# Scheduling of the first expert batch's transposed one-hot masks and of the gather work in the MoE phase

A Trainium2 kernel in Tile, reviewed for correctness before it was run.

## The reference

~~~python
import math
import jax, jax.numpy as jnp
from jax import lax
import numpy as np
D_MODEL = 1024
BATCH = 1
SEQ = 256
DEPTH = 2
LRU_WIDTH = D_MODEL // 2
LRU_HEADS = 8
LRU_HEAD_DIM = LRU_WIDTH // LRU_HEADS
CONV_WIDTH = 4
LRU_C = 8.0
RWKV_WIDTH = D_MODEL // 2
RWKV_HEAD_DIM = 64
RWKV_HEADS = RWKV_WIDTH // RWKV_HEAD_DIM
DECAY_LORA = 64
AAA_LORA = 64
GATE_LORA = 128
RWKV_IN = 3 * RWKV_WIDTH + DECAY_LORA + AAA_LORA + GATE_LORA
EVEN_IN = 2 * LRU_WIDTH + RWKV_IN
GN_EPS = 64e-5
DIFF_HEAD_DIM = 64
DIFF_HEADS = D_MODEL // (2 * DIFF_HEAD_DIM)
DIFF_V_DIM = 2 * DIFF_HEAD_DIM
QKV_DIM = 2 * DIFF_HEADS * 2 * DIFF_HEAD_DIM + DIFF_HEADS * DIFF_V_DIM
ROPE_DIM = DIFF_HEAD_DIM // 4
ROPE_THETA = 500000.0
Q_BLOCK = 128
FFN_DIM = 2816
N_EXPERTS = 8
TOP_K = 2
EXPERT_DIM = 3584
RMS_EPS = 1e-6
kernel_name = 'hybrid_rglru_rwkv7_diffattn_moe'
F32 = jnp.float32
def rms_norm(x, g, eps=RMS_EPS):
    xf = x.astype(F32)
    y = xf * lax.rsqrt(jnp.mean(jnp.square(xf), axis=-1, keepdims=True) + eps)
    return (y * g.astype(F32)).astype(x.dtype)
def token_shift(x):
    return jnp.pad(x, ((0, 0), (1, 0), (0, 0)))[:, :-1]
def swiglu(x, wg, wu, wd):
    return (jax.nn.silu(x @ wg) * (x @ wu)) @ wd
def causal_dwconv(x, w, b):
    y = lax.conv_general_dilated(x, w[:, None, :].astype(x.dtype), window_strides=(1,),
                                 padding=[(CONV_WIDTH - 1, 0)],
                                 dimension_numbers=('NWC', 'WIO', 'NWC'),
                                 feature_group_count=x.shape[-1])
    return y + b
def rg_lru(x, wa, ba, wx, bx, lam):
    B, T, _ = x.shape
    xf = x.astype(F32)
    xh = xf.reshape(B, T, LRU_HEADS, LRU_HEAD_DIM)
    gate_a = jnp.einsum('bthi,hij->bthj', xh, wa.astype(F32)).reshape(B, T, LRU_WIDTH) + ba
    gate_x = jnp.einsum('bthi,hij->bthj', xh, wx.astype(F32)).reshape(B, T, LRU_WIDTH) + bx
    log_a = -LRU_C * jax.nn.sigmoid(gate_a) * jax.nn.softplus(-lam.astype(F32))
    a = jnp.exp(log_a)
    u = jnp.sqrt(-jnp.expm1(2.0 * log_a)) * jax.nn.sigmoid(gate_x) * xf
    def combine(l, r):
        return (l[0] * r[0], r[0] * l[1] + r[1])
    _, h = lax.associative_scan(combine, (a, u), axis=1)
    return h.astype(x.dtype)
def rwkv7_scan(r, w, k, v, kk, a):
    B, T, H, N = r.shape
    def step(S, inp):
        r_t, w_t, k_t, v_t, kk_t, a_t = inp
        sa = jnp.einsum('bhvk,bhk->bhv', S, -kk_t)
        S = S * w_t[:, :, None, :] + sa[..., None] * (kk_t * a_t)[:, :, None, :] \
            + v_t[..., None] * k_t[:, :, None, :]
        o = jnp.einsum('bhvk,bhk->bhv', S, r_t)
        return S, o
    xs = tuple(jnp.moveaxis(t, 1, 0) for t in (r, w, k, v, kk, a))
    S0 = jnp.zeros((B, H, N, N), F32)
    _, o = lax.scan(step, S0, xs)
    return jnp.moveaxis(o, 0, 1)
def rwkv7_mixer(p, mu, w0, w2, a0, a2, g2, k_k, k_a, r_k, gn_w, gn_b):
    B, T, _ = p.shape
    pf = p.astype(F32)
    ps = pf + (token_shift(pf) - pf) * mu
    idx = np.cumsum([RWKV_WIDTH, RWKV_WIDTH, RWKV_WIDTH, DECAY_LORA, AAA_LORA]).tolist()
    r, k, v, xw, xa, xg = jnp.split(ps, idx, axis=-1)
    wlog = -jax.nn.softplus(-(w0 + jnp.tanh(xw) @ w2)) - 0.5
    decay = jnp.exp(-jnp.exp(wlog))
    a = jax.nn.sigmoid(a0 + xa @ a2)
    g = jax.nn.sigmoid(xg) @ g2
    def hs(t):
        return t.reshape(B, T, RWKV_HEADS, RWKV_HEAD_DIM)
    kk = hs(k * k_k)
    kk = kk / jnp.maximum(jnp.linalg.norm(kk, axis=-1, keepdims=True), 1e-12)
    k = k * (1.0 + (a - 1.0) * k_a)
    rh, kh, vh = hs(r), hs(k), hs(v)
    o = rwkv7_scan(rh, hs(decay), kh, vh, kk, hs(a))
    mean = jnp.mean(o, axis=-1, keepdims=True)
    var = jnp.mean(jnp.square(o - mean), axis=-1, keepdims=True)
    on = ((o - mean) * lax.rsqrt(var + GN_EPS)).reshape(B, T, RWKV_WIDTH) * gn_w + gn_b
    bonus = (jnp.sum(rh * kh * r_k, axis=-1, keepdims=True) * vh).reshape(B, T, RWKV_WIDTH)
    return (on + bonus) * g
def even_mixer(xn, w_in, conv_w, conv_b, gate_a_w, gate_a_b, gate_x_w, gate_x_b, lru_lambda,
               shift_mu, w0, w2, a0, a2, g2, k_k, k_a, r_k, gn_w, gn_b, w_out):
    proj = xn @ w_in
    lru_x, lru_g, rw = jnp.split(proj, [LRU_WIDTH, 2 * LRU_WIDTH], axis=-1)
    h = rg_lru(causal_dwconv(lru_x, conv_w, conv_b), gate_a_w, gate_a_b, gate_x_w, gate_x_b, lru_lambda)
    y_lru = jax.nn.gelu(lru_g) * h
    y_rwkv = rwkv7_mixer(rw, shift_mu, w0, w2, a0, a2, g2, k_k, k_a, r_k, gn_w, gn_b)
    y = jnp.concatenate([y_lru, y_rwkv.astype(y_lru.dtype)], axis=-1)
    return y @ w_out
def partial_rope(x, positions):
    half = ROPE_DIM // 2
    inv_freq = ROPE_THETA ** (-jnp.arange(0, ROPE_DIM, 2, dtype=F32) / ROPE_DIM)
    ang = positions.astype(F32)[:, :, None] * inv_freq
    cos = jnp.cos(ang)[:, :, None, None, :]
    sin = jnp.sin(ang)[:, :, None, None, :]
    xf = x.astype(F32)
    x1 = xf[..., :half]
    x2 = xf[..., half:ROPE_DIM]
    out = jnp.concatenate([x1 * cos - x2 * sin, x2 * cos + x1 * sin, xf[..., ROPE_DIM:]], axis=-1)
    return out.astype(x.dtype)
def diff_attention(xn, positions, w_qkv, q_norm, k_norm, lq1, lk1, lq2, lk2, subln, w_o, lambda_init):
    B, T, _ = xn.shape
    qkv = xn @ w_qkv
    qd = DIFF_HEADS * 2 * DIFF_HEAD_DIM
    q, k, v = jnp.split(qkv, [qd, 2 * qd], axis=-1)
    q = q.reshape(B, T, DIFF_HEADS, 2, DIFF_HEAD_DIM)
    k = k.reshape(B, T, DIFF_HEADS, 2, DIFF_HEAD_DIM)
    v = v.reshape(B, T, DIFF_HEADS, DIFF_V_DIM).astype(F32)
    q = partial_rope(rms_norm(q, q_norm), positions)
    k = partial_rope(rms_norm(k, k_norm), positions)
    lam = jnp.exp(jnp.sum(lq1.astype(F32) * lk1.astype(F32))) \
        - jnp.exp(jnp.sum(lq2.astype(F32) * lk2.astype(F32))) + lambda_init
    n_blk = T // Q_BLOCK
    qb = jnp.moveaxis(q.reshape(B, n_blk, Q_BLOCK, DIFF_HEADS, 2, DIFF_HEAD_DIM), 1, 0)
    kpos = jnp.arange(T)
    scale = DIFF_HEAD_DIM ** -0.5
    def block(args):
        q_blk, bi = args
        s = jnp.einsum('bqhcd,bkhcd->bhcqk', q_blk, k, preferred_element_type=F32) * scale
        qpos = bi * Q_BLOCK + jnp.arange(Q_BLOCK)
        s = jnp.where(kpos[None, :] <= qpos[:, None], s, -jnp.inf)
        p = jax.nn.softmax(s, axis=-1)
        attn = p[:, :, 0] - lam * p[:, :, 1]
        return jnp.einsum('bhqk,bkhe->bqhe', attn, v)
    o = lax.map(block, (qb, jnp.arange(n_blk)))
    o = jnp.moveaxis(o, 0, 1).reshape(B, T, DIFF_HEADS, DIFF_V_DIM)
    o = rms_norm(o, subln) * (1.0 - lambda_init)
    return o.reshape(B, T, DIFF_HEADS * DIFF_V_DIM).astype(xn.dtype) @ w_o
def moe_swiglu(xn, router, wg, wu, wd):
    B, T, D = xn.shape
    xt = xn.reshape(B * T, D)
    logits = (xt @ router).astype(F32)
    topv, topi = lax.top_k(logits, TOP_K)
    gates = jax.nn.softmax(topv, axis=-1)
    combine = jnp.sum(jax.nn.one_hot(topi, N_EXPERTS, dtype=F32) * gates[..., None], axis=1)
    y = jnp.zeros((B * T, D), F32)
    for e in range(N_EXPERTS):
        y = y + combine[:, e:e + 1] * swiglu(xt, wg[e], wu[e], wd[e]).astype(F32)
    return y.reshape(B, T, D).astype(xn.dtype)
def setup_inputs(seed: int = 0) -> dict:
    key = jax.random.key(seed)
    keys = jax.random.split(key, 64)
    counter = [0]
    def nk():
        kk = keys[counter[0]]
        counter[0] += 1
        return kk
    def nrm(shape, scale):
        return jax.random.normal(nk(), shape, F32) * scale
    def gain(shape):
        return 1.0 + nrm(shape, 0.02)
    ne = (DEPTH + 1) // 2
    no = DEPTH // 2
    D = D_MODEL
    x = jax.random.normal(nk(), (BATCH, SEQ, D), F32)
    positions = jnp.broadcast_to(jnp.arange(SEQ, dtype=jnp.int32), (BATCH, SEQ))
    u = jax.random.uniform(nk(), (ne, LRU_WIDTH), F32, 0.9, 0.999)
    s = u ** (1.0 / LRU_C)
    return {
        'x': x,
        'positions': positions,
        'e_ln_mix': gain((ne, D)),
        'e_w_in': nrm((ne, D, EVEN_IN), D ** -0.5),
        'e_conv_w': nrm((ne, CONV_WIDTH, LRU_WIDTH), CONV_WIDTH ** -0.5),
        'e_conv_b': nrm((ne, LRU_WIDTH), 0.01),
        'e_gate_a_w': nrm((ne, LRU_HEADS, LRU_HEAD_DIM, LRU_HEAD_DIM), LRU_HEAD_DIM ** -0.5),
        'e_gate_a_b': nrm((ne, LRU_WIDTH), 0.01),
        'e_gate_x_w': nrm((ne, LRU_HEADS, LRU_HEAD_DIM, LRU_HEAD_DIM), LRU_HEAD_DIM ** -0.5),
        'e_gate_x_b': nrm((ne, LRU_WIDTH), 0.01),
        'e_lru_lambda': jnp.log(s) - jnp.log1p(-s),
        'e_shift_mu': jax.random.uniform(nk(), (ne, RWKV_IN), F32),
        'e_w0': jax.random.uniform(nk(), (ne, RWKV_WIDTH), F32, -6.0, 1.0),
        'e_w2': nrm((ne, DECAY_LORA, RWKV_WIDTH), 0.1),
        'e_a0': nrm((ne, RWKV_WIDTH), 0.1),
        'e_a2': nrm((ne, AAA_LORA, RWKV_WIDTH), 0.1),
        'e_g2': nrm((ne, GATE_LORA, RWKV_WIDTH), GATE_LORA ** -0.5),
        'e_k_k': 0.85 + nrm((ne, RWKV_WIDTH), 0.02),
        'e_k_a': gain((ne, RWKV_WIDTH)),
        'e_r_k': nrm((ne, RWKV_HEADS, RWKV_HEAD_DIM), 0.1),
        'e_gn_w': gain((ne, RWKV_WIDTH)),
        'e_gn_b': nrm((ne, RWKV_WIDTH), 0.01),
        'e_w_out': nrm((ne, D, D), D ** -0.5),
        'e_ln_ffn': gain((ne, D)),
        'e_ffn_gate': nrm((ne, D, FFN_DIM), D ** -0.5),
        'e_ffn_up': nrm((ne, D, FFN_DIM), D ** -0.5),
        'e_ffn_down': nrm((ne, FFN_DIM, D), FFN_DIM ** -0.5),
        'o_ln_mix': gain((no, D)),
        'o_w_qkv': nrm((no, D, QKV_DIM), D ** -0.5),
        'o_q_norm': gain((no, DIFF_HEAD_DIM)),
        'o_k_norm': gain((no, DIFF_HEAD_DIM)),
        'o_lambda_q1': nrm((no, DIFF_HEAD_DIM), 0.1),
        'o_lambda_k1': nrm((no, DIFF_HEAD_DIM), 0.1),
        'o_lambda_q2': nrm((no, DIFF_HEAD_DIM), 0.1),
        'o_lambda_k2': nrm((no, DIFF_HEAD_DIM), 0.1),
        'o_subln': gain((no, DIFF_V_DIM)),
        'o_w_o': nrm((no, DIFF_HEADS * DIFF_V_DIM, D), D ** -0.5),
        'o_ln_ffn': gain((no, D)),
        'o_router': nrm((no, D, N_EXPERTS), D ** -0.5),
        'o_moe_gate': nrm((no, N_EXPERTS, D, EXPERT_DIM), D ** -0.5),
        'o_moe_up': nrm((no, N_EXPERTS, D, EXPERT_DIM), D ** -0.5),
        'o_moe_down': nrm((no, N_EXPERTS, EXPERT_DIM, D), EXPERT_DIM ** -0.5),
    }
def reference(x, positions, e_ln_mix, e_w_in, e_conv_w, e_conv_b, e_gate_a_w, e_gate_a_b,
              e_gate_x_w, e_gate_x_b, e_lru_lambda, e_shift_mu, e_w0, e_w2, e_a0, e_a2, e_g2,
              e_k_k, e_k_a, e_r_k, e_gn_w, e_gn_b, e_w_out, e_ln_ffn, e_ffn_gate, e_ffn_up,
              e_ffn_down, o_ln_mix, o_w_qkv, o_q_norm, o_k_norm, o_lambda_q1, o_lambda_k1,
              o_lambda_q2, o_lambda_k2, o_subln, o_w_o, o_ln_ffn, o_router, o_moe_gate,
              o_moe_up, o_moe_down):
    for i in range(DEPTH):
        j = i // 2
        if i % 2 == 0:
            h = rms_norm(x, e_ln_mix[j])
            x = x + even_mixer(h, e_w_in[j], e_conv_w[j], e_conv_b[j], e_gate_a_w[j], e_gate_a_b[j],
                               e_gate_x_w[j], e_gate_x_b[j], e_lru_lambda[j], e_shift_mu[j], e_w0[j],
                               e_w2[j], e_a0[j], e_a2[j], e_g2[j], e_k_k[j], e_k_a[j], e_r_k[j],
                               e_gn_w[j], e_gn_b[j], e_w_out[j])
            h = rms_norm(x, e_ln_ffn[j])
            x = x + swiglu(h, e_ffn_gate[j], e_ffn_up[j], e_ffn_down[j])
        else:
            lambda_init = 0.8 - 0.6 * math.exp(-0.3 * i)
            h = rms_norm(x, o_ln_mix[j])
            x = x + diff_attention(h, positions, o_w_qkv[j], o_q_norm[j], o_k_norm[j],
                                   o_lambda_q1[j], o_lambda_k1[j], o_lambda_q2[j], o_lambda_k2[j],
                                   o_subln[j], o_w_o[j], lambda_init)
            h = rms_norm(x, o_ln_ffn[j])
            x = x + moe_swiglu(h, o_router[j], o_moe_gate[j], o_moe_up[j], o_moe_down[j])
    return x
_drawn_inputs = setup_inputs
def setup_inputs(seed=0):
    import zlib
    import numpy as np
    out = dict(_drawn_inputs(seed))
    spreads = {}
    factors = {'e_gate_a_b': 53.718,
     'e_gate_x_b': 32.103,
     'e_k_k': 5.002,
     'e_k_a': 2.866,
     'e_gn_w': 3.786,
     'e_gn_b': 10.359,
     'o_k_norm': 3.207,
     'o_lambda_q1': 2.721,
     'o_subln': 10.871,
     'o_ln_ffn': 3.951}
    for name, (base, spread) in spreads.items():
        noise = np.random.default_rng([zlib.crc32(name.encode()), seed]).standard_normal(out[name].shape)
        drawn = base * np.exp(spread * noise) if base else spread * noise
        out[name] = __import__('jax').numpy.asarray(drawn.astype(out[name].dtype))
    for name, factor in factors.items():
        out[name] = (out[name] * factor).astype(out[name].dtype)
    return out
~~~

## The kernel before

This version passed the check below.

Parts that the change does not touch are left out, as marked.

~~~python
import itertools
import math
from contextlib import ExitStack
import numpy as np
import concourse.bass as bass
import concourse.bacc as bacc
import concourse.tile as tile
from concourse import mybir
from concourse.bass_utils import run_bass_kernel_spmd
F32 = mybir.dt.float32
F32R = mybir.dt.float32r
I32 = mybir.dt.int32
U8 = mybir.dt.uint8
AF = mybir.ActivationFunctionType
ALU = mybir.AluOpType
AX = mybir.AxisListType
PSUM = bass.MemoryType.PSUM
D = 1024
T = 256
NE = 8
FFN = 2816
ED = 3584
LAMBDA_INIT = 0.8 - 0.6 * math.exp(-0.3)
RMS_EPS = 1e-6
GN_EPS = 64e-5
C_DECAY = math.exp(-0.5)
NEG = -1.0e30
CAP = 96
CAPS = (96, 96, 96, 96, 96, 64, 64, 64)
BATCHES = ((0,), (5, 1), (2, 6), (3, 4), (7,))
UNITS = (256, 256, 256, 128)
NR3 = 2
PC = {}
# ... lines 34 to 39 left out
NPC = _n
CF = {"ident": (0, 128), "blk2": (128, 2), "iota8": (130, 8), "freq": (138, 8), "su": (146, 128),
      "ones": (274, 128), "blk": (402, 128), "iota": (530, 128), "caus": (658, 256), "id32": (914, 32)}
NCF = 946
NCF0 = 146
LEVELS = (1, 2, 4, 8, 16)
NCI = 256 + 32 * len(LEVELS)
# ... lines 47 to 73 left out
PLAN = "hhhhhhhhhhhhhhhhhhhhhhhhaahhhhhhaahaahhaaahhhhahhhbbbahhabhhhhhhbhaa0hb0h0h0hhhhfbhcbbfhfbfb0fhfcfhfchhhhb0ffffhhchbcb1111hcfcc1fgchhfffchf1hhccgcgg1hdgdf0ddddggfddgdfc2222gg2dd22ddd333ggff333f3ggggooooonoooN"
PLAN2 = "qqqqqqqqqQQQkkkQQqkqkqqQQ0QQQ0QQqQ1QQQQ1QK0v22QqqkKqqqqQk13KvKv2vvvVKK3vv4w45K3vV654VwyyxyozoV75V6vwVxV67VV7xVzozo"
K_ORDER = (0, 2, 1, 3, 4, 6, 5, 7)
NWARM = 8
def body(tc, I, out, stop=None):
    nc = tc.nc
    V, S, G, PE = nc.vector, nc.scalar, nc.gpsimd, nc.tensor
    with ExitStack() as ctx:
        def pool(st, name, bufs, **k):
            return st.enter_context(tc.tile_pool(name=name, bufs=bufs, reuse_waits="tile", **k))
# ... lines 84 to 87 left out
        xr = resid.tile([128, 2, D], F32, name="x")
        for t in range(2):
            nc.sync.dma_start(xr[:, t, :], I["x"][:, t, :])
        cf = consts.tile([128, NCF], F32, name="cf")
        pc = consts.tile([128, NPC], F32, name="pc")
        ci = consts.tile([128, NCI], U8, name="ci")
# ... lines 94 to 97 left out
        def P(name, i=None):
            a, w = PC[name]
            return pc[:, a:a + w] if i is None else pc[:, a + i:a + i + 1]
        ident = C("ident")
        def split(hi, lo, src, E=V):
# ... lines 103 to 106 left out
        def load(src, n=2048):
            pl, tag = raws[nraw[0] % len(raws)]
            raw = pl.tile([128, 2048], F32, name="raw", tag=tag)
# ... lines 110 to 112 left out
        def hi_lo():
            pl = wps[nw[0] % len(wps)]
            nw[0] += 1
            w = pl.tile([128, 2, 1024], F32R, name="w")
# ... lines 117 to 146 left out
        def rsqrt_steps(pl, x, n, name):
            y = pl.tile([128, n], I32, name=name + "y")
            t = pl.tile([128, n], F32, name=name + "t")
# ... lines 150 to 167 left out
        def x_part(hT, ps, tag, h, gain, ks=None):
            for k in (range(4 * h, 4 * h + 4, 2) if ks is None else ks):
                p = ps.tile([128, 2, T], F32, name=tag)
# ... lines 171 to 223 left out
        def new_hT():
            return (hTp.tile([128, 8, T], F32R, name="hThi"), hTp.tile([128, 8, T], F32R, name="hTlo"))
        ssp = pool(ctx, "ssp", 2)
        with ExitStack() as st:
# ... lines 228 to 233 left out
            dp = one.tile([128, 72], F32, name="dp")
# ... lines 235 to 245 left out
            raw0 = raws[0][0].tile([128, 2048], F32, name="raw")
# ... lines 247 to 251 left out
            with tc.tile_pool(name="m_n", bufs=1) as tp:
                ss = ssp.tile([128, 2, 2], F32, name="ss")
                junk = tp.tile([128, 2, 512], F32, name="junk")
                xn = tp.tile([128, 2, D], F32, name="xn")
# ... lines 256 to 267 left out
                p = psw.tile([128, 128], F32, name="pw")
# ... lines 269 to 281 left out
                pk = [(psc if k % 2 else pse).tile([128, 2, T], F32, name="pc" if k % 2 else "pe") for k in range(4)]
# ... lines 283 to 306 left out
            def proj(i):
# ... lines 308 to 310 left out
                p = psw.tile([128, T], F32, name="pw")
# ... lines 312 to 320 left out
            lora = one.tile([128, 3, 512], F32, name="lora")
            nc.sync.dma_start(lora, I["lora"])
            nc.sync.dma_start(cf[:, NCF0:], I["cf"][:, NCF0:])
            with tc.tile_pool(name="m_ci", bufs=1) as tp:
                ci32 = tp.tile([128, NCI], I32, name="ci32")
# ... lines 326 to 332 left out
            zero = one.tile([128, 128], F32, name="zero")
# ... lines 334 to 342 left out
            for i in range(4):
                t_ = ab.tile([128, 2, 2, 2, 2, 128], F32, name=f"AB{i}")
                G.memset(t_, 0.0)
                ABs.append(t_)
                t_ = ab.tile([128, 4, 128], F32, name=f"G{i}")
                G.memset(t_, 0.0)
                Gs.append(t_)
            for i in range(2):
                t_ = ab.tile([128, len(LEVELS), 4, 32], F32, name=f"X{i}")
# ... lines 352 to 354 left out
                t_ = ab.tile([64, 4, 64], F32, name=f"R64{i}")
# ... lines 356 to 371 left out
            wa = one.tile([128, T], F32, name="wa")
            xg = one.tile([128, T], F32, name="xg")
            def low_rank():
                p = [psw.tile([128, T], F32, name="pw") for _ in range(2)]
# ... lines 376 to 391 left out
            gw = one.tile([128, 2, 4, 128], F32, name="gw")
            yT = (one.tile([128, 8, T], F32R, name="yThi"), one.tile([128, 8, T], F32R, name="yTlo"))
            osb = one.tile([128, 2, 8, 64], F32, name="osb")
            mask = ci[:, 0:256][:, None, :].to_broadcast([128, 2, 256])
            st_ = [{} for _ in range(4)]
            def elem(hp):
                d = st_[hp]
                cs = slice(hp * 128, (hp + 1) * 128)
                k0 = wk.tile([128, T], F32, name="k0")
                shifted(k0, (yield from proj(2 + 3 * hp)), 6 + hp)
                r0 = wk.tile([128, T], F32, name="r0")
                shifted(r0, (yield from proj(3 + 3 * hp)), 2 + hp)
                v0 = wk.tile([128, T], F32, name="v0")
                shifted(v0, (yield from proj(4 + 3 * hp)), 10 + hp)
                pd = pse.tile([128, 2, T], F32, name="pe")
                mm(pd[:, 0, :], lora[:, 0, cs], wa)
                mm(pd[:, 1, :], lora[:, 1, cs], wa)
                ta = wk.tile([128, T], F32, name="ta", bufs=1)
                w = wk.tile([128, T], F32, name="tmp")
# ... lines 411 to 414 left out
                Wc = wk.tile([128, 2, 129], F32, name="Wc", bufs=1)
                Wi = wk.tile([128, 2, 128], F32, name="Wi", bufs=1)
                mid = wk.tile([128, 3], F32, name="mid", bufs=4)
# ... lines 418 to 426 left out
                sq = wk.tile([128, T], F32, name="tmp")
                S.activation(sq, k0, AF.Square, scale=P("k_k", hp))
                pn = pse.tile([128, 2, T], F32, name="pe")
# ... lines 430 to 432 left out
                kss = wk.tile([128, 4], F32, name="kss")
                V.tensor_scalar(kss, pn[:, 0, 0:4], 1e-24, None, op0=ALU.max)
                rn = rsqrt(wk, kss, 4, "kn")
                rnb = wk.tile([128, 4, 64], F32, name="rnb", bufs=1)
                S.activation(rnb, rn[:, :, None].to_broadcast([128, 4, 64]), AF.Copy)
                pn = pse.tile([128, 2, T], F32, name="pe")
# ... lines 439 to 441 left out
                kk = wk.tile([128, 2, 128], F32, name="kk", bufs=1)
# ... lines 443 to 445 left out
                ar = wk.tile([128, 2, 2, 128], F32, name="ar", bufs=4)
                V.scalar_tensor_tensor(ar[:, 0], kk, -1.0, Wc[:, :, 0:128], op0=ALU.mult, op1=ALU.mult)
                V.tensor_tensor(ar[:, 1], r0.rearrange("p (a b) -> p a b", a=2), Wc[:, :, 1:], op=ALU.mult)
                bw = wk.tile([128, 2, 128], F32, name="bw")
# ... lines 450 to 452 left out
                tk = wk.tile([128, T], F32, name="tmp")
                S.activation(tk, ta, AF.Identity, scale=kah[:, hp:hp + 1], bias=okah[:, hp:hp + 1])
                V.tensor_tensor(k0, k0, tk, op=ALU.mult)
                kw = wk.tile([128, 2, 128], F32, name="kw")
                V.tensor_tensor(kw, k0.rearrange("p (a b) -> p a b", a=2), Wi, op=ALU.mult)
                yield
                qb = wk.tile([128, T], F32, name="tmp")
                V.scalar_tensor_tensor(qb, r0, P("r_k", hp), k0, op0=ALU.mult, op1=ALU.mult)
                pb = pse.tile([128, 2, T], F32, name="pe")
                mm(pb[:, 0, :], C("blk"), qb)
                b_ = one.tile([128, T], F32, name=f"bon{hp}")
# ... lines 464 to 466 left out
            def ptile(hp):
                return psi[hp % 2].tile([128, 4, 128], F32, name="pi")
            def ctile():
                return psc.tile([128, 4, 128], F32, name="pc")
            def scores(hp):
                d = st_[hp]
                bw, kw, ar, v0 = d["bw"], d["kw"], d["ar"], d["v0"]
                AB = ABs[hp]
# ... lines 475 to 487 left out
                tok = ab.tile([128, 4, 128], F32, name="tok", bufs=4)
# ... lines 489 to 491 left out
            def inverse(hp):
# ... lines 493 to 505 left out
                R = None
                for n in range(nl):
                    Xp = blocks_mm(lambda c, b: AT(c, b, b), lambda c, b: id32[b] if n == 0 else R[b, c, :])
                    om = ci[:, 256 + 32 * n:288 + 32 * n][:, None, :].to_broadcast([128, 4, 32])
                    X = Xs[q][:, n]
# ... lines 511 to 514 left out
                    else:
                        Rp = blocks_mm(lambda c, b: Gm[b, c, :], lambda c, b: X[b, c, :])
                        R = wk.tile([128, 4, 32], F32, name=f"R{q}", bufs=1)
                        S.activation(R, Rp, AF.Copy)
                    Gm = wk.tile([128, 4, 32], F32, name=f"Gm{q}", bufs=1)
# ... lines 520 to 529 left out
                X = wk.tile([128, 4, 32], F32, name=f"R{q}", bufs=1)
# ... lines 531 to 546 left out
                X = wk.tile([128, 4, 64], F32, name=f"X64{q}", bufs=1)
# ... lines 548 to 554 left out
            def chain(hp):
                d = st_[hp]
                AB = ABs[hp]
                tok, ar, mid, Gf = d["tok"], d["ar"], d["mid"], Gs[hp]
                Sb = None
                for t in range(2):
# ... lines 561 to 567 left out
                    xs = wk.tile([128, 128], F32, name="xs", bufs=4)
# ... lines 569 to 574 left out
                    sa = wk.tile([128, 128], F32, name="sa", bufs=4)
# ... lines 576 to 578 left out
                    if t == 0:
                        mm(px[:, 2, :], tok[:, 3, :], vt, True, False)
                        mm(px[:, 2, :], tok[:, 2, :], sa, False, True)
                        Sb = wk.tile([128, 128], F32, name="Sb")
# ... lines 583 to 597 left out
            def gnorm(hp):
                o4 = osb[:, :, 2 * hp:2 * hp + 4, :]
                st8 = wk.tile([128, 2, 2, 4], F32, name="gst")
# ... lines 601 to 603 left out
                o2 = wk.tile([128, 2, 4, 64], F32, name="o2", bufs=1)
# ... lines 605 to 611 left out
                pg = pse.tile([128, 2, T], F32, name="pe")
# ... lines 613 to 616 left out
                pu = pse.tile([128, 2, T], F32, name="pe")
                for q in range(2):
                    mm(pu[:, q, :], lora[:, 2, (hp + q) * 128:(hp + q + 1) * 128], xg)
                for q in range(2):
                    hq = hp + q
                    y_ = wk.tile([128, T], F32, name="tmp")
# ... lines 623 to 626 left out
            hv_ = one.tile([128, 4, T], F32, name="hv")
            def lru(j):
                xc = wk.tile([128, T], F32, name="xc", bufs=1)
                tav = wk.tile([128, T], F32, name="tav", bufs=1)
                txv = wk.tile([128, T], F32, name="txv", bufs=1)
                av = wk.tile([128, T], F32, name="av", bufs=1)
# ... lines 633 to 638 left out
                pgt = psw.tile([128, 2, T], F32, name="pw")
# ... lines 640 to 645 left out
                a2 = wk.tile([128, T], F32, name="tmp2")
# ... lines 647 to 654 left out
            def lru_gate(*js):
              for j in js:
                p = yield from proj(18 + j)
                g2 = wk.tile([128, T], F32, name="tmp2")
# ... lines 659 to 667 left out
            ss1 = ssp.tile([128, 2, 2], F32, name="ss")
            def out_half(kh):
                for h in range(2):
                    acc = [psw.tile([128, 512], F32, name="pw") for _ in range(2)]
                    yield from tok_steps(acc, yT, range(4 * kh, 4 * kh + 4), wtile(I["w_out"][2 * h + kh], 2), True, True)
                    add_half(acc, h)
                    if kh == 1:
                        x_part(hT1, pse, "pe", h, "ln1")
                        sq_part(ss1, h, wk.tile([128, 512], F32, name="o2", bufs=1))
# ... lines 677 to 690 left out
            over = set()
            todo = {"h": (heads(), ())}
            for hp in range(4):
                todo["abcd"[hp]] = tail(inverse(hp), f"i{hp}"), (f"h{hp}",) + ((f"i{hp - 2}",) if hp > 1 else ())
                todo["0123"[hp]] = tail(chain(hp), f"c{hp}"), (f"i{hp}",)
            todo["n"] = norm_of(0), ("c0", "c1")
            todo["f"] = seq(lru(0), lru(1), lru(2), lru(3)), ("h0",)
            todo["g"] = lru_gate(0, 1, 2, 3), ("l0",)
            todo["o"] = out_half(0), ("g3",)
            used = []
            def step(n):
                g, need = todo[n]
                if n == "g" and min(used.count("g") // 4, 3) > used.count("f") // 6 - 1:
                    return False
                if not over.issuperset(need):
                    return False
                if next(g, todo) is todo:
                    del todo[n]
                    return True
                used.append(n)
# ... lines 711 to 723 left out
            for n in PLAN:
                late_.append(n)
                k = 0
                while k < len(late_):
                    m = late_[k]
                    if m not in todo:
                        late_.pop(k)
                    elif m not in late_[:k] and step(m):
                        late_.pop(k)
                        k = 0
                    else:
                        k += 1
            while any(n not in "fgo" for n in todo):
                for n in list(todo):
                    if n in todo:
                        step(n)
            early.close()
# ... lines 741 to 745 left out
            for n in "fgo":
                while n in todo:
                    step(n)
            run(out_half(1))
# ... lines 750 to 754 left out
        def expert_weights():
            def rows(m, r, u):
                per = 8 if m == "m_gu" else 4
                e = ranks[r]
                for i in range(per * u, per * u + (per if UNITS[u] == 256 else per // 2)):
                    yield I[m][e, i] if isinstance(e, int) else I[m][bass.ds(e, 1), i].rearrange("e p n -> (e p) n")
            last = None
            for r in itertools.chain(*BATCHES):
# ... lines 763 to 772 left out
        def tables():
            rows = tabp.tile([128, 5, 64], F32, name="rows")
            nc.scalar.dma_start(rows, I["rows"].broadcast_to([128, 5, 64]))
            posi = tabp.tile([128, 2], I32, name="posi")
            nc.scalar.dma_start(posi, I["pos"])
            posf = tabp.tile([128, 2], F32, name="posf")
            V.tensor_copy(posf, posi)
            ang = tabp.tile([128, 2, 8], F32, name="ang")
            for t in range(2):
                V.tensor_scalar(ang[:, t, :], C("freq"), posf[:, t:t + 1], None, op0=ALU.mult)
            rk = tabp.tile([128, 2, 8], F32, name="rk")
            MAGIC = 12582912.0
# ... lines 785 to 792 left out
            sn = tabp.tile([128, 2, 8], F32, name="sn")
            cn = tabp.tile([128, 2, 8], F32, name="cn")
# ... lines 795 to 798 left out
            tab = tabp.tile([128, 2, 4, 2, 8], F32, name="tab")
# ... lines 800 to 804 left out
            dots = tabp.tile([128, 2], F32, name="dots")
            for n in range(2):
                jk = tabp.tile([128, 64], F32, name="jk")
# ... lines 808 to 810 left out
            nlam = tabp.tile([128, 1], F32, name="nlam")
            V.tensor_tensor(nlam, dots[:, 1:2], dots[:, 0:1], op=ALU.subtract)
            V.tensor_scalar(nlam, nlam, LAMBDA_INIT, None, op0=ALU.subtract)
            subg = tabp.tile([128, 1], F32, name="subg")
            V.tensor_scalar(subg, P("sub"), 1.0 - LAMBDA_INIT, None, op0=ALU.mult)
            rt = tabp.tile([128, 8, NE], F32, name="rt")
# ... lines 817 to 821 left out
        comb = rout.tile([128, 2, NE], F32, name="comb")
        slot = rout.tile([128, 3, NE], F32, name="slot")
        comb2 = rout.tile([128, 2, NE], F32, name="comb2")
        slot2 = rout.tile([128, 3, NE], F32, name="slot2")
        key = rout.tile([128, NE], F32, name="key")
        key8 = rout.tile([128, NE], F32, name="key8")
        rank = rout.tile([128, NE], mybir.dt.uint32, name="rank")
        perm = rout.tile([128, NE, NE], F32, name="perm")
        pjk = rout.tile([128, 3, NE, NE], F32, name="pjk")
        cmax = rout.tile([128, 2], F32, name="cmax")
        cint = rout.tile([128, 1], I32, name="cint")
        m8 = rout.tile([128, 2, 8], F32, name="m8")
        i8 = rout.tile([128, 2, 8], mybir.dt.uint32, name="i8")
        f8 = rout.tile([128, 2, 8], F32, name="f8")
        o12 = rout.tile([128, 2, 2, NE], F32, name="o12")
        sel = rout.tile([128, 2, NE], F32R, name="sel")
        cr = rout.tile([128, 2, 128], F32R, name="cr")
        ge = rout.tile([128, 2, 2], F32, name="ge")
        with ExitStack() as st:
# ... lines 841 to 846 left out
            pr = pst.tile([128, 2, T], F32, name="pt")
            for t in range(2):
                mm(pr[:, 0, t * 128:(t + 1) * 128], rs[:, t:t + 1].to_broadcast([128, 128]), ident)
            rb = one.tile([128, T], F32, name="rb")
            S.activation(rb, pr[:, 0, :], AF.Copy)
            rb2 = rb[:, None, :].to_broadcast([128, 2, T])
            fT = (one.tile([128, 22, T], F32R, name="fThi"), one.tile([128, 22, T], F32R, name="fTlo"))
            def up(src):
                wt = wtile(src, 2)
                p = ps.tile([128, 2, T], F32, name="pu")
# ... lines 857 to 862 left out
            def down(acc, h, c):
                if c < 5:
                    wt = wtile(I["f_down"][h, c], 2)
                else:
                    wt = wtile(I["f_dtail"][h], 1, 1024)
                tok_mm(acc, fT, range(4 * c, min(4 * c + 4, 22)), wt, c == 0, c == 5)
            acc = [psa.tile([128, 512], F32, name=f"acc{t}") for t in range(2)]
            for j in range(11):
                pg = up(I["f_gate"][j])
                pu = up(I["f_up"][j])
                g = wk.tile([128, 2, T], F32, name="g")
                u = wk.tile([128, 2, T], F32, name="u")
# ... lines 875 to 884 left out
            ss2 = ssp.tile([128, 2, 2], F32, name="ss")
            for h in range(2):
                if h == 1:
                    acc = [psa.tile([128, 512], F32, name=f"acc{t}") for t in range(2)]
                for c in range(0 if h else 5, 6):
                    down(acc, h, c)
                add_half(acc, h)
                x_part(hT, pst, "pt", h, "ln2")
                sq_part(ss2, h, wk.tile([128, 2, T], F32, name="u").rearrange("p a b -> p (a b)"))
        if stop == "ffn":
            return dump()
        with ExitStack() as st:
# ... lines 897 to 905 left out
            rs2 = ssp.tile([128, 2], F32, name="rs2")
            V.tensor_tensor(rs2, rs, rs, op=ALU.mult)
            V.tensor_scalar(rs2, rs2, 1.0 / 64, None, op0=ALU.mult)
            def qkv(j):
                pq = [psq.tile([128, 512], F32, name="pq") for _ in range(2)]
# ... lines 911 to 913 left out
            oT = (one.tile([128, 8, T], F32R, name="oThi"), one.tile([128, 8, T], F32R, name="oTlo"))
            qT = [one.tile([128, 8, T], F32, name="qT0")]
            qT.append(two.tile([128, 8, T], F32, name="qT1"))
            def late(n):
                return lp.tile([128, 512], F32, name=n)
            vs = two.tile([128, 2, D], F32, name="vs")
            caus = C("caus")
            def qk_in(hh, d):
                d["ss"] = ss = wk.tile([128, 2, 2, 8], F32, name="qss")
                d["qs"] = qs = raw5.tile([128, 2048], F32, name="raw").rearrange(
# ... lines 924 to 932 left out
            def qk_fin(hh, d):
# ... lines 934 to 941 left out
                for t in range(2):
# ... lines 943 to 945 left out
                    m = wk.tile([128, 4, 2, 8, 8], F32, name="rm", bufs=1)
# ... lines 947 to 952 left out
                    for q in range(2):
                        p = pss.tile([128, 4, 128], F32, name="pt")
# ... lines 955 to 957 left out
                        S.activation(qT[q][:, 4 * hh:4 * hh + 4, t * 128:(t + 1) * 128], p, AF.Copy,
                                     scale=P("qg" if q == 0 else "kg"))
                        yield
            def v_in(hh):
# ... lines 962 to 967 left out
            def soft(h):
                mx = wk.tile([128, 4], F32, name="mx")
                sm = wk.tile([128, 4], F32, name="sm")
                s = wk.tile([128, 2, 384], F32, name="s")
                ps_ = [pss.tile([128, 384], F32, name="pt") for _ in range(2)]
# ... lines 973 to 997 left out
                pt = ps.tile([128, 4, 128], F32, name="pa")
                for b in range(3):
                    PE.transpose(pt[:, b, :], s[:, 0, b * 128:(b + 1) * 128], ident)
                aTs[h] = aT = wk.tile([128, 3, 128], F32, name="aT", bufs=6)
                S.activation(aT, pt[:, 0:3, :], AF.Copy)
                yield
            def weigh(h0):
                po = pso.tile([128, 2, 2, 128], F32, name="po")
# ... lines 1006 to 1015 left out
                ss = wk.tile([128, 2, 2], F32, name="oss")
# ... lines 1017 to 1022 left out
                p = ps.tile([128, 2, 2, 128], F32, name="pa")
# ... lines 1024 to 1043 left out
            def turned(h, t):
                p = pss.tile([128, 4, 128], F32, name="pt")
# ... lines 1046 to 1076 left out
            def warm(n):
                p = ps.tile([128, 512], F32, name="pa")
# ... lines 1079 to 1090 left out
            def first_out():
                for h in range(2):
                    acc[h] = [psq.tile([128, 512], F32, name="pq") for _ in range(2)]
# ... lines 1094 to 1100 left out
            for h in range(8):
                todo2[str(h)] = [soft(h), ["K" if h > 3 else "k"] + ([str(h - 2)] if h > 1 else [])
                                 + (["wxyz"[h // 2 - 3]] if h > 5 else [])]
            for n in range(4):
                todo2["wxyz"[n]] = [weigh(2 * n), [str(2 * n), str(2 * n + 1), "vV"[n // 2]] + (["wxyz"[n - 2]] if n > 1 else [])]
            length = dict(q=20, k=7, Q=20, K=7, v=10, V=10, o=4)
            length.update({c: 3 for c in "01234567wxyz"})
# ... lines 1108 to 1117 left out
            for c in PLAN2:
                late_.append(c)
                k = 0
                while k < len(late_):
# ... lines 1122 to 1124 left out
                    elif m not in late_[:k] and step2(m):
                        late_.pop(k)
                        k = 0
                    else:
                        k += 1
            while any(count2[c] < length[c] for c in length):
# ... lines 1131 to 1136 left out
            rT = one.tile([128, 8, T], F32, name="rT", tag="qT0")
            ss3 = ssp.tile([128, 2, 2], F32, name="ss")
            pp = pso.tile([128, 3, NE], F32, name="po")
# ... lines 1140 to 1145 left out
            W = Stream(expert_weights())
# ... lines 1147 to 1151 left out
            pl[0] = psq.tile([128, 512], F32, name="pq")
# ... lines 1153 to 1161 left out
            pl[1] = psq.tile([128, 512], F32, name="pq")
# ... lines 1163 to 1166 left out
            for _ in range(5):
                next(first)
            squared(0, 1)
            w_o(1, wt[1][1:], 1, 1, 1)
            added(1, 1)
            logits(0, 1)
            turned(1, 1)
            squared(1, 1)
            run(first)
            norm = rstd_steps(ssp, ss3, "rs")
            warm(2)
            logits(1, 1)
            warm(2)
            second = top2(1)
            for _ in range(5):
                next(second)
                next(norm)
            rs3 = result_of(norm)
            run(second)
            warm(2)
        if stop == "attn":
            ms.close()
            return dump()
        mid_st.close()
        with ExitStack() as st:
            wk = pool(st, "e_wk", 2)
            raws = raws + [(wps[0], "w")] * 3 + [(wps[3], "w")] + [(pool(st, "raw3", NR3), "raw")] * NR3
            psg = pool(st, "e_psg", 1, space=PSUM)
            psd = pool(st, "e_psd", 1, space=PSUM)
            ps = pool(st, "e_ps", 3, space=PSUM)
            xa = wk.tile([128, 2, D], F32, name="xa", bufs=1)
            ln3 = P("ln3")
            def ranking():
                V.scalar_tensor_tensor(key, slot[:, 2, :], 8.0, C("iota8"), op0=ALU.mult, op1=ALU.subtract)
                V.memset(key[:, 0:1], 1.0e6)
                V.max(key8, key)
                V.max_index(rank, key8, key)
                V.tensor_copy(key8, rank)
                V.tensor_tensor(perm, key8[:, :, None].to_broadcast([128, NE, NE]),
                                C("iota8")[:, None, :].to_broadcast([128, NE, NE]), op=ALU.is_equal)
                ordered(slot2, slot, 3)
            def read_ranks():
                for r in range(1, NE):
                    ranks[r] = nc.values_load(rank[0:1, r:r + 1].bitcast(I32), engines=[mybir.EngineType.SP],
                                              min_val=0, max_val=NE - 1)
            def ordered(dst, src, n):
                V.tensor_tensor(pjk[:, :n], src[:, :, None, :].to_broadcast([128, n, NE, NE]),
                                perm[:, None, :, :].to_broadcast([128, n, NE, NE]), op=ALU.mult)
                V.tensor_reduce(dst, pjk[:, :n], axis=AX.X, op=ALU.add)
            def onehot(batch, caps, base):
                n = sum(caps)
                oh = wk.tile([128, 2, 2 * CAP], F32, name="oh", bufs=1)
                ohs = wk.tile([128, 2, 2 * CAP], F32, name="ohs", bufs=1)
                for t in range(2):
                    o = 0
                    for r, cap in zip(batch, caps):
                        sl = (slot2 if ranked else slot)[:, t, r:r + 1]
                        iot = C("iota")[:, :cap]
                        if base is not None:
                            V.tensor_scalar(oh[:, t, o:o + cap], iot, float(base + CAPS[r]), sl, op0=ALU.add,
                                            op1=ALU.is_equal)
                        else:
                            V.tensor_scalar(oh[:, t, o:o + cap], iot, sl, None, op0=ALU.is_equal)
                        o += cap
                    V.tensor_scalar(ohs[:, t, :n], oh[:, t, :n], rs3[:, t:t + 1], None, op0=ALU.mult)
                return oh, ohs
            def gather(xg, ohs, k, n):
                p = ps.tile([128, 2, 2 * CAP], F32, name="pt")
                for i in range(2):
                    for t in range(2):
                        mm(p[:, i, :n], xr[:, t, (k + i) * 128:(k + i + 1) * 128], ohs[:, t, :n], t == 0, t == 1)
                S.activation(xg[:, k, :n], p[:, 0, :n], AF.Copy, scale=ln3[:, k:k + 1])
                V.tensor_scalar(xg[:, k + 1, :n], p[:, 1, :n], ln3[:, k + 1:k + 2], None, op0=ALU.mult)
            def back(oT, oh, caps):
                p = ps.tile([128, 2, 2, 128], F32, name="pt")
                o = 0
                for a, cap in enumerate(caps):
                    for t in range(2):
                        PE.transpose(p[:cap, a, t, :], oh[:, t, o:o + cap], ident)
                    S.activation(oT[:cap, a], p[:cap, a], AF.Copy)
                    o += cap
            def hidden(W, G, n, xs):
                p = psg.tile([128, 3, 512], F32, name="gu")
                per = 256 // n
                for k in range(8):
                    if k % per == 0:
                        w = W.next()
                    for g in range(G):
                        for c in range(4):
                            o = (k % per * 4 + c) * 2 * n
                            mm(p[32 * c:32 * c + 32, g, :2 * n], xs(k, g), w[:, o:o + 2 * n], k == 0, k == 7)
                sg = wk.tile([128, 3, 256], F32, name="sg", bufs=1)
                S.activation(sg[:, :G, :n], p[:, :G, :n], AF.Silu)
                V.tensor_tensor(sg[:, :G, :n], p[:, :G, n:2 * n], sg[:, :G, :n], op=ALU.mult)
                return sg
            def turn(sg, G, n):
                nq = n // 128
                hT = wk.tile([128, 6, 128], F32, name="hT")
                todo_ = [(g, q) for g in range(G) for q in range(nq)]
                for b in range(0, len(todo_), 4):
                    part = todo_[b:b + 4]
                    p = ps.tile([128, 4, 128], F32, name="pt")
                    for i, (g, q) in enumerate(part):
# ... lines 1270 to 1272 left out
            DOWN = {3: [(0, 0, 0, 512, 0, 0, 1), (1, 1, 0, 512, 0, 0, 1), (2, 2, 0, 512, 0, 0, 1),
# ... lines 1274 to 1277 left out
            def down(W, dn, hT, G, n, first, last):
                nq = n // 128
                for i in range(4 * nq):
                    c, q = divmod(i, nq)
                    if i % 2 == 0:
                        w = W.next()
                    o = i % 2 * 1024
                    for cg, g, a, wd, b, at, fresh in DOWN[G]:
                        mm(dn[32 * cg:32 * cg + 32, b, at:at + wd], hT[:, g, q, c, :], w[:, o + a:o + a + wd],
                           first and i == 0 and bool(fresh), last and i == 4 * nq - 1)
            def give_back(r, a, dn, G, oT, fresh, done):
                n = 32 * G
                y = wk.tile([128, D], F32, name="y", bufs=1)
                yh = wk.tile([128, D], F32R, name="yh", bufs=1)
                yl = wk.tile([128, D], F32R, name="yl", bufs=1)
                S.activation(y[:n, :512], dn[:n, 0, :], AF.Copy)
                if G == 2:
                    V.tensor_copy(y[:n, 512:], dn[64:128, 0, :])
                else:
                    V.tensor_copy(y[:n, 512:768], dn[:n, 1, :256])
                    for g in range(3):
                        src = dn[96:128, g // 2, g % 2 * 256:(g % 2 + 1) * 256]
                        dst = y[32 * g:32 * g + 32, 768:]
                        if g % 2:
                            V.tensor_copy(dst, src)
                        else:
                            S.activation(dst, src, AF.Copy)
                for h in range(2):
                    w = slice(h * 512, (h + 1) * 512)
                    split(yh[:n, w], yl[:n, w], y[:n, w])
                def give(h, t):
                    w = slice(h * 512, (h + 1) * 512)
                    p = ps.tile([128, 512], F32, name="pt")
                    for v in (yh, yl):
                        mm(p, oT[:n, a, t, :], v[:n, w], v is yh, v is yl)
                    V.scalar_tensor_tensor(xa[:, t, w], p, comb2[:, t, r:r + 1], (xr if fresh else xa)[:, t, w],
                                           op0=ALU.mult, op1=ALU.add)
                    if done:
                        nc.sync.dma_start(out[t * 128:(t + 1) * 128, w], xa[:, t, w])
                return [lambda h=h, t=t: give(h, t) for h in range(2) for t in range(2)]
            def experts(base, W, first=None, second=None):
                def caps_of(batch):
                    return [CAPS[r] if base is None else CAP for r in batch]
                def new_batch(b):
                    caps = caps_of(BATCHES[b])
                    oh, ohs = onehot(BATCHES[b], caps, base)
                    xg = wk.tile([128, 8, 2 * CAP], F32, name="xg")
                    oT = wk.tile([128, 2, 2, 128], F32R, name="ohT", bufs=3)
                    return xg, oT, [lambda k=k: gather(xg, ohs, k, sum(caps)) for k in range(0, 8, 2)] + \
                        [lambda: back(oT, oh, caps)]
                xg, oT, todo = new_batch(0)
                for f in todo:
                    f()
                todo = []
                if first:
                    first()
                last = None
                for b, batch in enumerate(BATCHES):
                    for a, r in enumerate(batch):
                        caps = caps_of(batch)
                        G, at = caps[a] // 32, sum(caps[:a])
                        more = []
                        if a == len(batch) - 1 and b < len(BATCHES) - 1:
                            nxg, noT, more = new_batch(b + 1)
                        def xs(k, g):
                            return xg[:, k, at + 32 * g:at + 32 * g + 32]
                        for u, n in enumerate(UNITS):
                            sg = hidden(W, G, n, xs)
                            if last:
                                lr, la, lG, lu, lhT, ldn, loT = last
                                down(W, ldn, lhT, lG, UNITS[lu], lu == 0, lu == len(UNITS) - 1)
                                if lu == len(UNITS) - 1:
                                    todo += give_back(lr, la, ldn, lG, loT, lr == 0 and base is None, False)
                            if u == 0:
                                dn = psd.tile([128, 2, 512], F32, name="dn")
                            last = r, a, G, u, turn(sg, G, n), dn, oT
                            if second:
                                second()
                                second = None
                            if u in (0, 3):
                                for f in more[:2 if u == 0 else None]:
                                    f()
                                more = more[2:]
                            else:
                                for f in todo[:2]:
                                    f()
                                todo = todo[2:]
                    if b < len(BATCHES) - 1:
                        xg, oT = nxg, noT
                lr, la, lG, lu, lhT, ldn, loT = last
                down(W, ldn, lhT, lG, UNITS[lu], lu == 0, True)
                for f in give_back(lr, la, ldn, lG, loT, False, True):
                    f()
            def token_weights():
                V.tensor_tensor(ge[:, :, 1], m8[:, :, 1], m8[:, :, 0], op=ALU.subtract)
                V.tensor_tensor(ge[:, :, 1], ge[:, :, 1], rs3, op=ALU.mult)
                S.activation(ge[:, :, 1], ge[:, :, 1], AF.Tanh, scale=0.5)
                V.tensor_scalar(ge[:, :, 0], ge[:, :, 1], -0.5, 0.5, op0=ALU.mult, op1=ALU.add)
                V.tensor_scalar(ge[:, :, 1], ge[:, :, 1], 0.5, 0.5, op0=ALU.mult, op1=ALU.add)
                V.tensor_tensor(o12, o12, ge[:, :, :, None].to_broadcast([128, 2, 2, NE]), op=ALU.mult)
                V.tensor_tensor(comb, o12[:, :, 0], o12[:, :, 1], op=ALU.add)
                ordered(comb2, comb, 2)
                for i, (r0, r1) in enumerate(((0, 5), (5, NE))):
                    V.tensor_reduce(cmax[:, i:i + 1], slot2[:, 2, r0:r1], axis=AX.X, op=ALU.max)
                V.tensor_scalar(cmax[:, 1:2], cmax[:, 1:2], float(CAPS[0] - CAPS[7]), None, op0=ALU.add)
                V.tensor_tensor(cmax[:, 0:1], cmax[:, 0:1], cmax[:, 1:2], op=ALU.max)
                V.tensor_copy(cint, cmax[:, 0:1])
            ranked = False
            def first():
                nonlocal ranked
                ranking()
                ranked = True
                W.load_to(len(raws))
                token_weights()
            experts(None, W, first, read_ranks)
            ms.close()
            cnt = nc.values_load(cint[0:1, 0:1], min_val=0, max_val=T + CAP)
            for over in (0, CAP):
                with tc.If(cnt > CAP + over):
                    experts(over, Stream(expert_weights()))
def _pack(inputs):
    f = {k: np.asarray(v) for k, v in inputs.items()}
    cf, ci = _shape_constants()
    A = {"cf": cf, "ci": ci}
    def cols(v):
        return v.reshape(-1, 128).T
    def blocks(w, nk, width):
        R, Cc = w.shape[-2:]
        lead = w.shape[:-2]
        n = len(lead)
        w = w.reshape(lead + (R // (128 * nk), nk, 128, Cc // width, width))
        w = w.transpose(tuple(range(n)) + (n + 3, n, n + 2, n + 1, n + 4))
        return np.ascontiguousarray(w).reshape(lead + (Cc // width * (R // (128 * nk)), 128, nk * width))
    def pairs(w):
# ... lines 1412 to 1432 left out
    for a, n in ((0, 256), (1024, 256), (2048, 256), (3072, 128)):
        w = np.stack([f[k][0][..., a:a + 4 * n].reshape(NE, 8, 128, 4, n) for k in ("o_moe_gate", "o_moe_up")], axis=4)
        gu.append(w.reshape(NE, 8, 128, 8 * n) if n == 256 else
                  w.reshape(NE, 4, 2, 128, 1024).transpose(0, 1, 3, 2, 4).reshape(NE, 4, 128, 2048))
    A["m_gu"] = np.ascontiguousarray(np.concatenate(gu, axis=1))
# ... lines 1438 to 1476 left out
def kernel(**inputs):
    A = _pack(inputs)
    nc = bacc.Bacc("TRN2", target_bir_lowering=False, num_devices=1)
    I = {k: nc.dram_tensor(k, v.shape, mybir.dt.from_np(v.dtype), kind="ExternalInput").ap() for k, v in A.items()}
    o = nc.dram_tensor("out_0_dram", (T, D), F32, kind="ExternalOutput").ap()
# ... lines 1482 to 1486 left out
~~~

## The change

The first expert batch needs only its gathered activations before expert matmuls can start; the transposed one-hot matrix is needed much later, when results are scattered back. The change therefore runs only the four gathers up front and moves the first batch's `back` into the work interleaved with expert 0. The one-hot tile `oh` gets a second buffer, because the first batch's mask must now outlive the construction of the next one. The interleaved work is regrouped so that three items follow unit 0 and the rest follow unit 3.

~~~diff
--- before.py
+++ after.py
@@ -1214,9 +1214,9 @@
                                 perm[:, None, :, :].to_broadcast([128, n, NE, NE]), op=ALU.mult)
                 V.tensor_reduce(dst, pjk[:, :n], axis=AX.X, op=ALU.add)
             def onehot(batch, caps, base):
                 n = sum(caps)
-                oh = wk.tile([128, 2, 2 * CAP], F32, name="oh", bufs=1)
+                oh = wk.tile([128, 2, 2 * CAP], F32, name="oh", bufs=2)
                 ohs = wk.tile([128, 2, 2 * CAP], F32, name="ohs", bufs=1)
                 for t in range(2):
                     o = 0
                     for r, cap in zip(batch, caps):
@@ -1325,11 +1325,11 @@
                     oT = wk.tile([128, 2, 2, 128], F32R, name="ohT", bufs=3)
                     return xg, oT, [lambda k=k: gather(xg, ohs, k, sum(caps)) for k in range(0, 8, 2)] + \
                         [lambda: back(oT, oh, caps)]
                 xg, oT, todo = new_batch(0)
-                for f in todo:
+                for f in todo[:4]:
                     f()
-                todo = []
+                later, todo = todo[4:], []
                 if first:
                     first()
                 last = None
                 for b, batch in enumerate(BATCHES):
@@ -1338,8 +1338,9 @@
                         G, at = caps[a] // 32, sum(caps[:a])
                         more = []
                         if a == len(batch) - 1 and b < len(BATCHES) - 1:
                             nxg, noT, more = new_batch(b + 1)
+                            more, later = more[:2] + later + more[2:], []
                         def xs(k, g):
                             return xg[:, k, at + 32 * g:at + 32 * g + 32]
                         for u, n in enumerate(UNITS):
                             sg = hidden(W, G, n, xs)
@@ -1354,11 +1355,11 @@
                             if second:
                                 second()
                                 second = None
                             if u in (0, 3):
-                                for f in more[:2 if u == 0 else None]:
+                                for f in more[:3 if u == 0 else None]:
                                     f()
-                                more = more[2:]
+                                more = more[3:]
                             else:
                                 for f in todo[:2]:
                                     f()
                                 todo = todo[2:]
~~~

## The check

The check is the build for the chip, then a run in the instruction-level simulator with its race detector on. The run must end, and the outputs must be finite and agree with the reference within bounds. The ways it can end:

A. it passes
B. a data race: two accesses to the same memory (SBUF, PSUM or DRAM) that nothing orders, a PSUM bank conflict among them
C. a semaphore race: a wait that different increments can meet, or an increment or clear that is not ordered with a wait and can change what the wait sees
D. deadlock or hang: instructions wait on each other for ever, whether the build finds the cycle, the simulator stops, or the run times out
E. NaN or inf turns up in an output or on the way
F. wrong values: finite, but they differ from the reference by more than the check allows
G. a read of memory that was never written or still holds another tile's data, or an access out of bounds
H. the build refuses the kernel: no space, an operand or instruction that the hardware rules do not allow, or a check of the builder such as low-precision accumulation
I. the chip stops the program with an error

## The review, before the run

**Deferred closure.** `later, todo = todo[4:], []` keeps exactly one lambda, `back(oT, oh, caps)`. These names are locals of that `new_batch` call, so rebinding `xg, oT = nxg, noT` in `experts` cannot redirect it. It still transposes batch 0's mask into batch 0's `oT`, the object that `last` carries.

**Does it run, once, and in time?** `BATCHES[0]` is `(0,)`, so its only expert satisfies `a == len(batch) - 1 and b < len(BATCHES) - 1`. There `more` becomes gather0, gather1, back of batch 0, gather2, gather3, back of batch 1: six items.
- Unit 0 runs the first three and `more[3:]` leaves three. Unit 3 runs all of those, since the slice end is None.
- `later` is then empty, so nothing repeats.
- The other transitions have five items: three gathers at unit 0, then one gather and the `back` at unit 3. The next `xg` is complete before the next batch's `hidden`.
- The reader of batch 0's `oT` is `give`. It is created at unit 0 of batch 1 and run at units 1 and 2, well after the write.

**`oh`.** VectorE writes it in `onehot`; PE reads it in `back`. `new_batch(1)` now writes a mask while batch 0's is unread. With one slot that would be circular in program order: the new mask would wait for a `back` emitted after gathers that need the new mask. `bufs=2` gives it another slot. Batch 2's mask reuses slot 0 only after batch 0's `back`, emitted during expert 0. At most two are live.

**`ohs`, still `bufs=1`.** All four gathers of batch 0 are emitted before `new_batch(1)`. For later batches they finish by unit 3, before the next construction. Safe.

**`xg`, two slots.** One batch is being consumed and one filled. Running a third gather earlier does not add a third live tile. Safe.

**`ohT`, three slots.** First writes stay in the order batch 0, batch 1, and so on, because back of batch 0 (unit 0) precedes back of batch 1 (unit 3). Safe.

**PSUM.** `gu` takes 3 banks, `dn` 2 and `pt` 3, which is all 8 and unchanged. The gather tile is 2×192×4 = 1536 B and the `back` tile 2×2×128×4 = 2048 B, each within one bank. Each `pt` tile is filled and evacuated inside its helper, so extra items at unit 0 only wait for rotation. The moved transposes write their own bank and cannot disturb accumulation in `dn`.

**Uninitialised bytes.** `back` writes and copies only `[:cap]` for existing members, and `give` reads `oT[:n, a, t, :]` with n = 32·G = cap. Unchanged.

**Ranking.** Batch 0's mask is still computed from `slot` before `first()` sets `ranked`; only its transpose moves. Batch 1 uses `slot2` as before. `read_ranks`, the weight stream and its consumption order are untouched.

**Overflow branches.** `experts(over, ...)` follows the same path with caps of 96. The second `oh` slot rotates like the existing multi-buffered tags there. No explicit semaphores are involved.

**Numerics.** Same operands and same accumulation order.

**Least trusted: SBUF space.** The extra slot costs 2×192×4 = 1536 B per partition.
- `e_wk` was about 50 KiB: xa 8, oh 1.5, ohs 1.5, xg 12, ohT 6, sg 3, hT 6, y/yh/yl 12. It becomes 51.5 KiB.
- `xr` adds 8 KiB, the constants roughly 4.6, routing tiles about 3, small statistics under 1.
- The SBUF page of the Trainium skill gives about 208 KiB usable, leaving near 142 KiB before the change for weight buffers.
- These come in 8 KiB pieces, so even filled to the last whole piece (17) about 6 KiB remains. If the rotary tables are still allocated, roughly 3 KiB remains.

The omitted pool declarations prevent an exact sum, but 1.5 KiB probably fits.

Chances: A 87%, B 1%, C 1%, D 2%, E 0.5%, F 1%, G 1%, H 6%, I 0.5%.

Forecast: A.

## The result

The version passed the check. It also gave the right result on a Trainium2 chip.

## An earlier try

An earlier version of this change deadlocked:

~~~text
DeadlockException: Deadlock detected!
Tile oh_5960 (needed by I-5962, InstTensorScalarPtr from kernel.py::1229) is waiting for a slot of tag 'oh' (without tag= or offset=, a tile's tag is its name) of pool 'e_wk' (bufs=1); all of that tag's slots are held by oh_5890.
Tile raw_6430 (needed by I-6431, InstDMACopy from kernel.py::111) is waiting for a slot of tag 'raw' (without tag= or offset=, a tile's tag is its name) of pool 'raw2' (bufs=5); all of that tag's slots are held by raw_5715, raw_6328, raw_6360, raw_6374, raw_6388.
If the tiles on a line above must be live at the same time, raise bufs= for their tag or give some of them another tag.
  line 1483, in kernel: with tile.TileContext(nc) as tc:
~~~

From that version to this one:

~~~diff
--- before.py
+++ after.py
@@ -1209,19 +1209,19 @@
                 for r in range(1, NE):
                     ranks[r] = nc.values_load(rank[0:1, r:r + 1].bitcast(I32), engines=[mybir.EngineType.SP],
                                               min_val=0, max_val=NE - 1)
             def ordered(dst, src, n):
                 V.tensor_tensor(pjk[:, :n], src[:, :, None, :].to_broadcast([128, n, NE, NE]),
                                 perm[:, None, :, :].to_broadcast([128, n, NE, NE]), op=ALU.mult)
                 V.tensor_reduce(dst, pjk[:, :n], axis=AX.X, op=ALU.add)
             def onehot(batch, caps, base):
                 n = sum(caps)
-                oh = wk.tile([128, 2, 2 * CAP], F32, name="oh", bufs=1)
+                oh = wk.tile([128, 2, 2 * CAP], F32, name="oh", bufs=2)
                 ohs = wk.tile([128, 2, 2 * CAP], F32, name="ohs", bufs=1)
                 for t in range(2):
                     o = 0
                     for r, cap in zip(batch, caps):
                         sl = (slot2 if ranked else slot)[:, t, r:r + 1]
                         iot = C("iota")[:, :cap]
                         if base is not None:
                             V.tensor_scalar(oh[:, t, o:o + cap], iot, float(base + CAPS[r]), sl, op0=ALU.add,
                                             op1=ALU.is_equal)
~~~

## Which parts matter

Each of these was run through the same check:

- the change without its part at lines 1218 to 1218 (from `oh = wk.tile([128, 2, 2 * CAP], F32, name="oh", bufs=1)`) of the kernel before: deadlocked ("DeadlockException: Deadlock detected! / Tile oh_5960 (needed by I-5962, InstTensorScalarPtr from kernel.py::1229) is waiting for a slot of tag 'oh' (without tag= or offset=, a tile's tag is its name) of pool 'e_wk' (bufs=1); all of that tag's slots are held by oh_5890. / Tile raw_6430 (needed by I-6431, InstDMACopy from kernel.py::111) is waiting for a slot of tag 'raw' (without tag= or offset=, a tile's tag is its name) of pool 'raw2' (bufs=5); all of that tag's slots are held by raw_5715, raw_6328, raw_6360, raw_6374, raw_6388.")
- the change without its part at lines 1342 to 1342 (from `def xs(k, g):`) of the kernel before: was refused by the build ("  line 1482, in kernel: with tile.TileContext(nc) as tc:")

## Why

The risk is the lifetime of `oh`, and the runs decide it. In code order:

1. `new_batch(0)` writes batch 0's mask.
2. Batch 0's four gathers run.
3. `new_batch(1)`, inside rank 0's pass, writes batch 1's mask and its `ohs`.
4. Unit 0 then runs gathers 0 and 1 of batch 1, and only after them batch 0's `back`, the last reader of the first mask.

Two masks are therefore live between steps 3 and 4, and `name="oh", bufs=2` provides for exactly that.

With `bufs=1`, both the earlier try and the run without this part deadlocked. The holder `oh_5890` comes first in code order and the waiter `oh_5960` after it. Line 1229 is the `else` write, so `base` is None and this is the main pass. From batch 1 on, each `back` stands before the next mask's first write. So the stuck pair must be the first two masks.

The cycle closes as follows. The second mask waits for the first one's slot. That slot is freed by batch 0's `back`. In code order the `back` takes its "pt" tile after the two gathers of batch 1, and tiles of one tag are first written in code order. Those gathers read `ohs`, which is computed from the second mask. The "pt" step is inferred, since the message names only `oh` and `raw`.

The `raw` line fits as a consequence: later units also need "pt" tiles that come after the stuck gathers, so weight tiles stay held. That too is inference.

The second decisive place is `more, later = more[:2] + later + more[2:], []`, the only call path left for batch 0's `back`. Without it nothing writes batch 0's `oT`, yet `give` reads `oT[:n, a, t, :]`. That version was refused by the build. The printed text shows only the line of the context, so the missing write as the reason is inferred.

The other places hold by the code:

- **Once and in time.** `BATCHES[0]` is `(0,)`, so rank 0's pass gets six items: three after unit 0, three after unit 3. `later` is emptied in the same statement. `give` for rank 0 is queued at unit 0 of the next expert and runs at units 1 and 2, after the `back`.
- **Right objects.** The lambda holds the `oh`, `oT` and `caps` of its own `new_batch` call; `xg, oT = nxg, noT` does not reach them. `last` carries the same `oT` to `give_back`.
- **`ohs`, one slot.** Batch 0's gathers all stand before `new_batch(1)`. Later batches finish their gathers at unit 3, before the next mask.
- **`ohT`, three slots.** Batch 0's is first written at unit 0 and batch 1's at unit 3.
- **PSUM.** `gu` takes 3 banks, `dn` 2 and "pt" 3; the change adds none.
- **Space.** The extra slot costs 2×192×4 = 1536 bytes per partition, and the build accepted it.
- **Numbers.** Operands and accumulation order stay the same. In the main pass batch 0's mask still comes from `slot` before `ranked` is set.

A slip close by would be `more[:3]` paired with the old `more = more[2:]`: the third item would be issued again at unit 3 (not run).

The evidence does not settle whether the check's inputs took the overflow branches under `tc.If(cnt > CAP + over)`, nor what the new order does for speed.

## On a chip

The chip run gave the right result, so nothing in this change is left open for that run. In general a simulator pass does not carry over its fill of unwritten memory: for PSUM, the PSUM page of the Trainium skill says that data and written-bits persist from one kernel to the next within a process, so a missing write there would meet old contents (or zeros in a fresh process) instead of NaN. `oT` lies in SBUF, which that statement does not cover. The code shown writes the region of `oT` that is read, in `back`, before `give` reads it.

## The review in hindsight

The forecast was right. The deciding step was the `oh` paragraph: "the new mask would wait for a `back` emitted after gathers that need the new mask". The earlier try and the run without `bufs=2` deadlocked on exactly that pair, so the review found the hazard and the line that removes it.

One link was thinner than it looked. The review called the one-slot case "circular in program order", but did not say what keeps the `back` behind those gathers. One link that blocks the `back`, by the inference above, is the shared "pt" tag: `gather` and `back` both take `p = ps.tile(..., name="pt")`, and first writes of one tag keep code order. The conclusion was unaffected.

The step "Does it run, once, and in time?" also covered the other needed part, the merge of `later` into `more`, whose removal the build refused. The largest remaining doubt, 1536 bytes of SBUF, was left open as a probability and the build settled it.

## What to carry to other kernels

When the last reader of a tile is postponed, find the next first write of the same tag and check which comes first in the code. If the write comes first and the postponed reader depends on work behind that write, for instance through another tag whose tiles are first written in code order, one slot deadlocks; a second slot, another tag or an earlier place for the reader avoids it. When a step is taken out of one list, find the line that puts it into another: here the version without that line was refused by the build.
